# A change to a kernel

A Trainium2 kernel in raw Bass. Each change is traced through the code before it is run; then its result is given, and at the end why.

## The inputs

From the reference program:

~~~python
D_MODEL = 1024
BATCH = 1
SEQ = 2048
DEPTH = 1
HEAD_DIM = 64
ATTN_GROUPS = ((128, 1), (512, 4), (2048, 16))
N_ATTN_GROUPS = len(ATTN_GROUPS)
HEADS_PER_GROUP = 8
N_ATTN_HEADS = N_ATTN_GROUPS * HEADS_PER_GROUP
ATTN_OUT_WIDTH = HEADS_PER_GROUP * HEAD_DIM
QKV_WIDTH = 3 * N_ATTN_HEADS * HEAD_DIM
BLOCK = 128
REL_BUCKETS = 32
REL_MAX_DIST = 2048
SSM_WIDTH = D_MODEL // 2
SSM_GROUP = 16
SSM_GROUPS = SSM_WIDTH // SSM_GROUP
SSM_STATE = 64
IN_WIDTH = QKV_WIDTH + SSM_WIDTH + 2 * D_MODEL
N_EXPERTS = 32
TOP_K = 4
D_FF = D_MODEL
SWIGLU_LIMIT = 7.0
SWIGLU_ALPHA = 1.702
EPS = 1e-6
kernel_name = "hybrid_dilated_attn_s5_moe_block"
~~~

The reference program's inputs, by name, type and shape:

~~~text
x: float32 [1, 2048, 1024]
g_mix: float32 [1, 1024]
w_in: float32 [1, 1024, 7168]
q_gain: float32 [1, 3, 64]
k_gain: float32 [1, 3, 64]
rel_bias: float32 [32, 24]
ssm_a_re: float32 [1, 32, 64]
ssm_a_im: float32 [1, 32, 64]
ssm_log_dt: float32 [1, 32]
ssm_b_re: float32 [1, 32, 64, 16]
ssm_b_im: float32 [1, 32, 64, 16]
ssm_c_re: float32 [1, 32, 16, 64]
ssm_c_im: float32 [1, 32, 16, 64]
ssm_d: float32 [1, 512]
w_glu: float32 [1, 512, 512]
b_glu: float32 [1, 512]
w_attn_proj: float32 [1, 512, 1024]
w_ssm_proj: float32 [1, 512, 1024]
w_out: float32 [1, 1024, 1024]
g_ffn: float32 [1, 1024]
w_router: float32 [1, 1024, 32]
b_router: float32 [1, 32]
w_gate_up: float32 [1, 32, 1024, 2048]
b_gate_up: float32 [1, 32, 2048]
w_down: float32 [1, 32, 1024, 1024]
b_down: float32 [1, 32, 1024]
~~~

## The kernel

This version passes the check below. Parts that the changes do not touch are left out, as marked.

~~~python
from contextlib import ExitStack
import numpy as np
import concourse.bass as bass
from concourse import mybir
ALU = mybir.AluOpType
ACT = mybir.ActivationFunctionType
AX = mybir.AxisListType
F32 = mybir.dt.float32
F32R = mybir.dt.float32r
I32 = mybir.dt.int32
U32 = mybir.dt.uint32
ds = bass.ds
# ... lines 13 to 15 left out
S = 2048
NT = S // P
# ... lines 18 to 24 left out
CH = 512
NCH = S // CH
NBLK = CH // P
# ... lines 28 to 97 left out
def project(nc, x, g_row, w_in, ident, ssm, rel_bias, onehot, prm, tab_d, rows_d, rep_d, u_d, qkv_d, gate_d):
# ... lines 99 to 117 left out
    with ExitStack() as ctx:
# ... lines 119 to 158 left out
        before = [sum(k == Q for k in kinds[:n]) for n in range(len(kinds) + 1)]
# ... lines 160 to 164 left out
        with nc.Block() as block:
# ... lines 166 to 169 left out
            def _(sp):
# ... lines 171 to 180 left out
                def store(n):
# ... lines 182 to 184 left out
                    if kind == GATE:
                        f, c = divmod(t, NCH)
# ... lines 187 to 251 left out
            def _(pe):
                def turn(b):
                    pe.wait_ge(h_ready, b + 1)
                    for h in range(2):
                        if b:
                            pe.wait_ge(hl_ready, 2 * (b - 1) + h + 1)
                        for k in range(4):
                            last = pe.transpose(pt[h][:, k * P:(k + 1) * P],
                                                xt[b % XR][:, (4 * h + k) * P:(4 * h + k + 1) * P], ident[:, :])
                        last.then_inc(turned, 1)
                turn(0)
                for m, (kind, _, _) in enumerate(mats):
                    for t in range(NT):
                        n = m * NT + t
                        if m == 0 and t + 1 < NT:
                            turn(t + 1)
# ... lines 268 to 271 left out
                        for k in range(KD):
# ... lines 273 to 275 left out
                            if kind == GATE:
                                f, c = divmod(t, NCH)
# ... lines 278 to 1049 left out
                            turn_q(n + 1)
                        elif j == 2:
                            turn_k(n + 1)
                    if 0 <= step - 2 < NU:
                        turn_p(step - 2)
                    if 0 <= step - 3:
                        values(step - 3)
            @block.scalar
            def _(act):
                act.wait_ge(zeros, 2)
                def save_q(n):
                    act.wait_ge(q_turned, n + 1)
                    for e in range(2):
                        rows = slice(DH * e, DH * e + DH)
                        act.activation(qz[n % 2][rows, e:HG:2, :], qk[rows, :, :], ACT.Copy).then_inc(q_ready, 1)
                def probabilities(u):
                    n, j = divmod(u, PB)
                    off = first(n)
                    for e in range(2):
                        h = 2 * j + e
                        act.wait_ge(s_read, 2 * u + e + 1)
                        if e == 0 and u >= 3:
                            act.wait_ge(t_mm, u - 2)
                        act.activation(pp[u % 3][:, e, off:], sc[u % 3][:, e, off:], ACT.Exp, bias=ao[n % AO][:, h, DH:DH + 1],
                                       scale=-1.0, accum_out=ao[n % AO][:, h, DH + 1:DH + 2]).then_inc(p_ready, 1)
                def save_o(n):
                    act.wait_ge(pv_mm, PB * (n + 1))
                    act.activation(ao[n % AO][:, :, 0:DH], ob[n % 2][:, :].rearrange("p (h d) -> p h d", h=HG),
                                   ACT.Copy).then_inc(o_saved, 1)
                save_q(0)
                for u in range(NU):
                    n, j = divmod(u, PB)
                    probabilities(u)
                    if j == 0 and n + 1 < NBL:
                        save_q(n + 1)
                    if j == 3 and n:
                        save_o(n - 1)
                save_o(NBL - 1)
            @block.vector
            def _(dve):
                dve.wait_ge(gain_in, 64)
                dve.scalar_tensor_tensor(gains[1][:, :], gains[0][:, :], -(DH ** -0.5), gains[1][:, :], ALU.mult,
                                         ALU.mult).then_inc(gain_ready, 1)
                dve.wait_ge(gain_ready, 1)
                def save_k(n):
                    g = blocks[n][0]
                    dve.wait_ge(k_turned, n + 1)
                    dve.tensor_scalar(kT[n % 2][:, :, P:2 * P], qk[:, :, :], gains[1][:, g:g + 1], None,
                                      ALU.mult).then_inc(k_ready, 1)
                def add_bias(u):
                    n, j = divmod(u, PB)
                    off = first(n)
                    if j == 0 and blocks[n][0] != blocks[n - 1][0]:
                        dve.wait_ge(bias_in[blocks[n][0]], 16)
                    if j == 0 and n >= AO:
                        dve.wait_ge(ao_out[n % AO], 16 * (n // AO))
                    dve.wait_ge(s_mm, u + 1)
                    if u >= 3:
                        dve.wait_ge(p_ready, 2 * (u - 3) + 2)
                    for e in range(2):
                        h = 2 * j + e
                        dve.tensor_tensor_reduce(sc[u % 3][:, e, off:], sb[u % 3][:, e, off:],
                                                 bias[:, HG * blocks[n][0] + h, off:], 1.0, MASKED, ALU.add, ALU.min,
                                                 ao[n % AO][:, h, DH:DH + 1]).then_inc(s_read, 1)
                def save_p(u):
                    off = first(u // PB)
                    dve.wait_ge(t_mm, u + 1)
                    if u >= 3:
                        dve.wait_ge(pv_mm, u - 2)
                    dve.tensor_copy(ppT[u % 3][:, :, off:], tb[u % 2][:, :, off:]).then_inc(pt_ready, 1)
                save_k(0)
                for step in range(NU + 2):
                    n, j = divmod(step, PB)
                    if step < NU:
                        add_bias(step)
                    if j == 2 and n + 1 < NBL:
                        save_k(n + 1)
                    if step >= 2:
                        save_p(step - 2)
def mix(nc, ident, yT_d, att_d, gate_d, weights, b_glu, w_out, spare, mixed_d):
# ... lines 1130 to 1135 stand in the diff
        ring = [t_.sb(f"ring{r}", [P, 2, CH]) for r in range(GR)]
        gh, gl, wsh, wsl, wah, wal = weights
        bg = t_.sb("bg", [P, KA])
        a_at, c_at, m_at = KA * CH, KA * CH + 2 * NG * HG * RW, KA * CH + 2 * NG * HG * RW + 2 * AW
        y = spare[:, 0:a_at].rearrange("p (k n) -> p k n", k=KA)
        yh, yl, ah, al = ([t_.sb(f"{n}{z}", [P, KA, CH], F32R) for z in range(2)] for n in ("yh", "yl", "ah", "al"))
        sg = [t_.sb(f"sg{z}", [P, CH]) for z in range(2)]
        mx = [t_.sb(f"mx{r}", [P, CH]) for r in range(MR)]
        tb = [t_.sb(f"tb{z}", [P, CH]) for z in range(2)]
        a = [[spare[:, a_at + n * HG * RW:a_at + (n + 1) * HG * RW].rearrange("p (h w) -> p h w", h=HG)
              for n in range(z * NG, (z + 1) * NG)] for z in range(2)]
        low, den, rden = ([t_.sb(f"{n}{z}", [P, HG]) for z in range(2)] for n in ("low", "den", "rden"))
        dif, wgt, part = ([t_.sb(f"{n}{z}", [P, NG, HG]) for z in range(2)] for n in ("dif", "wgt", "part"))
        comb, (m1, m2) = ([spare[:, at + n * AW:at + (n + 1) * AW] for n in range(2)] for at in (c_at, m_at))
        pg = [t_.ps(f"g{z}") for z in range(2)]
        pt = [t_.ps(f"t{z}", (P, NFT, P)) for z in range(2)]
        po = [t_.ps(f"o{z}") for z in range(OB)]
        ring_in = [t_.sem(f"ring_in{r}") for r in range(GR)]
        a_in = [t_.sem(f"a_in{z}") for z in range(2)]
        mx_out = [t_.sem(f"mx_out{r}") for r in range(MR)]
        (bg_in, y_in, yh_ready, yl_ready, glu_mm, sig, gated, y2h_ready, y2l_ready, step, added,
         dif_ready, w_ready, combined, turned, ah_ready, al_ready, mm, weighed_a, weighed_b, mx_ready, wo_in) = t_.sems(
            "bg_in y_in yh_ready yl_ready glu_mm sig gated y2h_ready y2l_ready step added "
            "dif_ready w_ready combined turned ah_ready al_ready mm weighed_a weighed_b mx_ready wo_in")
        def flat(t):
            return t[:, :, :].rearrange("p k n -> p (k n)")
        with nc.Block() as block:
            @block.sync
            def _(sp):
                def load_gates(t):
                    c, o = divmod(t, NO)
                    r = t % GR
                    if t >= GR:
                        sp.wait_ge(weighed_a, t - GR + 1)
                        sp.wait_ge(weighed_b, t - GR + 1)
                    sp.dma_start(ring[r][:, :, :], gate_d[:, o:2 * NO:NO, c * CH:(c + 1) * CH]).then_inc(ring_in[r], 16)
                def load_y(c):
                    if c:
                        sp.wait_ge(y2l_ready, c)
                    sp.dma_start(y[:, :, :], yT_d[:, :, c * CH:(c + 1) * CH]).then_inc(y_in, 16)
                def load_att(n):
                    if n >= 2:
                        sp.wait_ge(combined, n - 1)
                    for g in range(NG):
                        sp.dma_start(a[n % 2][g][:, :, :].rearrange("p h w -> p (h w)"),
                                     att_d[g, n * P:(n + 1) * P, :]).then_inc(a_in[n % 2], 16)
                def store(t):
                    c, o = divmod(t, NO)
                    sp.wait_ge(mx_ready, t + 1)
                    sp.dma_start(mixed_d[:, o, c * CH:(c + 1) * CH], mx[t % MR][:, :]).then_inc(mx_out[t % MR], 16)
                load_y(0)
                load_att(0)
                load_att(1)
                sp.dma_start(bg[:, :], b_glu).then_inc(bg_in, 16)
                for n in range(2, NBLK + 2):
                    load_att(n)
                for t in range(GR):
                    load_gates(t)
                for c in range(NCH):
                    for o in range(NO):
                        t = c * NO + o
                        if o == 0 and c + 1 < NCH:
                            load_y(c + 1)
                        if t + GR < NCH * NO:
                            load_gates(t + GR)
                        if c == NCH - 1 and o < 4:
                            if o == 0:
                                sp.wait_ge(y2l_ready, NCH)
                                sp.wait_ge(turned, NT)
                            sp.dma_start(spare[:, 2 * o * D:2 * (o + 1) * D],
                                         w_out[:, 2 * o:2 * (o + 1), :].rearrange("p k n -> p (k n)")).then_inc(wo_in, 16)
                        if c + 1 < NCH and o < NBLK and NBLK * (c + 1) + o + 2 < NT:
                            load_att(NBLK * (c + 1) + o + 2)
                        store(t)
                sp.wait_ge(wo_in, 64)
                for r in range(MR):
                    sp.wait_ge(mx_out[r], 16 * len(range(r, NCH * NO, MR)))
            @block.tensor
            def _(pe):
                def turn(n):
                    pe.wait_ge(combined, n + 1)
                    if n >= 2:
                        pe.wait_ge(al_ready, n - 1)
                    for f in range(NFT):
                        last = pe.transpose(pt[n % 2][:, f, :], comb[n % 2][:, f * P:(f + 1) * P], ident[:, :])
                    last.then_inc(turned, 1)
                def glu(c, parts=range(KA)):
                    z = c % 2
                    pe.wait_ge(yl_ready, c + 1)
                    for f in parts:
                        if KA * c + f >= 2:
                            pe.wait_ge(sig, KA * c + f - 1)
                        for k in range(KA):
                            for w, x in ((gh, yh), (gh, yl), (gl, yh)):
                                last = pe.matmul(pg[f % 2][:, :], w[:, k, f * P:(f + 1) * P], x[z][:, k, :],
                                                 start=(k == 0 and w is gh and x is yh), stop=(k == KA - 1 and w is gl))
                        last.then_inc(glu_mm, 1)
                def product(c, o, j):
                    z, t = c % 2, c * NO + o
                    b = (2 * t + j) % OB
                    if t >= 2:
                        pe.wait_ge((weighed_b, weighed_a)[j], t - 1)
                    if o == 0:
                        pe.wait_ge(*((y2l_ready, c + 1), (al_ready, NBLK * c + NBLK))[j])
                    wh, wl, xh, xl = ((wsh, wsl, yh, yl), (wah, wal, ah, al))[j]
                    for k in range(KA):
                        for w, x in ((wh, xh), (wh, xl), (wl, xh)):
                            last = pe.matmul(po[b][:, :], w[:, k, o * P:(o + 1) * P], x[z][:, k, :],
                                             start=(k == 0 and w is wh and x is xh), stop=(k == KA - 1 and w is wl))
                    last.then_inc(mm, 1)
                glu(0, range(KA // 2))
                turn(0)
                glu(0, range(KA // 2, KA))
                turn(1)
                product(0, 0, 0)
                product(0, 1, 0)
                turn(2)
                turn(3)
                for c in range(NCH):
                    more = c + 1 < NCH
# ... lines 1256 to 1265 stand in the diff
                def split_y(c):
                    act.wait_ge(y_in, 16 * c + 16)
                    if c >= 2:
                        act.wait_ge(mm, 2 * NO * (c - 1))
                    act.activation(flat(yh[c % 2]), flat(y), ACT.Copy).then_inc(yh_ready, 1)
                def sigmoid(c, f):
                    act.wait_ge(glu_mm, KA * c + f + 1)
                    if KA * c + f >= 2:
                        act.wait_ge(gated, KA * c + f - 1)
                    act.activation(sg[f % 2][:, :], pg[f % 2][:, :], ACT.Sigmoid, bias=bg[:, f:f + 1]).then_inc(sig, 1)
                def split_gated(c):
                    act.wait_ge(gated, KA * c + KA)
                    act.activation(flat(yh[c % 2]), flat(y), ACT.Copy).then_inc(y2h_ready, 1)
                def weigh(n):
                    act.wait_ge(dif_ready, n + 1)
                    if n >= 2:
                        act.wait_ge(combined, n - 1)
                    act.activation(wgt[n % 2][:, :, :], dif[n % 2][:, :, :], ACT.Exp).then_inc(w_ready, 1)
                def save(n):
                    act.wait_ge(turned, n + 1)
                    act.activation(ah[n // NBLK % 2][:, :, n % NBLK * P:(n % NBLK + 1) * P], pt[n % 2][:, :, :],
                                   ACT.Copy).then_inc(ah_ready, 1)
                split_y(0)
                weigh(0)
                weigh(1)
                act.wait_ge(bg_in, 16)
                sigmoid(0, 0)
                sigmoid(0, 1)
                save(0)
                sigmoid(0, 2)
                sigmoid(0, 3)
                split_gated(0)
                save(1)
                weigh(2)
                weigh(3)
# ... lines 1301 to 1316 stand in the diff
                def split_y(c):
                    dve.wait_ge(yh_ready, c + 1)
                    tt(flat(yl[c % 2]), flat(y), flat(yh[c % 2]).bitcast(F32), ALU.subtract).then_inc(yl_ready, 1)
                def gate(c, f):
                    dve.wait_ge(sig, KA * c + f + 1)
                    tt(y[:, f, :], y[:, f, :], sg[f % 2][:, :], ALU.mult).then_inc(gated, 1)
                def split_gated(c):
                    dve.wait_ge(y2h_ready, c + 1)
                    tt(flat(yl[c % 2]), flat(y), flat(yh[c % 2]).bitcast(F32), ALU.subtract).then_inc(y2l_ready, 1)
                chain = Steps(dve, step)
                def compare(n):
                    z = n % 2
                    dve.wait_ge(a_in[z], 16 * NG * (n // 2) + 16 * NG)
                    m = [x[:, :, DH] for x in a[z]]
                    chain(tt(low[z][:, :], m[0], m[1], ALU.min))
                    chain(tt(low[z][:, :], low[z][:, :], m[2], ALU.min))
                    for g in range(NG):
                        last = tt(dif[z][:, g, :], low[z][:, :], m[g], ALU.subtract)
                    last.then_inc(dif_ready, 1)
                def combine(n):
                    z = n % 2
                    dve.wait_ge(w_ready, n + 1)
                    for g in range(NG):
                        last = tt(part[z][:, g, :], wgt[z][:, g, :], a[z][g][:, :, DH + 1], ALU.mult)
                    chain(last)
                    chain(tt(den[z][:, :], part[z][:, 0, :], part[z][:, 1, :], ALU.add))
                    chain(tt(den[z][:, :], den[z][:, :], part[z][:, 2, :], ALU.add))
                    chain(dve.reciprocal(rden[z][:, :], den[z][:, :]))
                    chain(tt(part[z][:, :, :], wgt[z][:, :, :], rden[z][:, :].unsqueeze(1).to_broadcast([P, NG, HG]),
                             ALU.mult))
                    def weighted(dst, g):
                        return tt(dst[:, :].rearrange("p (h d) -> p h d", h=HG), a[z][g][:, :, 0:DH],
                                  part[z][:, g, :].unsqueeze(2).to_broadcast([P, HG, DH]), ALU.mult)
                    weighted(m1, 0)
                    weighted(m2, 1)
                    if n >= 2:
                        dve.wait_ge(turned, n - 1)
                    chain(weighted(comb[z], 2))
                    tt(m1[:, :], m1[:, :], m2[:, :], ALU.add).then_inc(added, 1)
                    dve.wait_ge(added, n + 1)
                    tt(comb[z][:, :], comb[z][:, :], m1[:, :], ALU.add).then_inc(combined, 1)
                def save(n):
                    part_ = (slice(None), slice(None), slice(n % NBLK * P, (n % NBLK + 1) * P))
                    z = n // NBLK % 2
                    dve.wait_ge(ah_ready, n + 1)
                    tt(al[z][part_], pt[n % 2][:, :, :], ah[z][part_].bitcast(F32), ALU.subtract).then_inc(al_ready, 1)
                def weighed(t):
                    r = t % GR
                    dve.wait_ge(ring_in[r], 16 * (t // GR) + 16)
                    dve.wait_ge(mm, 2 * t + 1)
                    if t >= 2:
                        dve.wait_ge(mx_ready, t - 1)
                    tt(tb[t % 2][:, :], po[2 * t % OB][:, :], ring[r][:, 1, :], ALU.mult).then_inc(weighed_b, 1)
                    dve.wait_ge(mm, 2 * t + 2 if t else 3)
                    if t >= MR:
                        dve.wait_ge(mx_out[t % MR], 16 * (t // MR))
                    tt(mx[t % MR][:, :], po[(2 * t + 1) % OB][:, :], ring[r][:, 0, :], ALU.mult).then_inc(weighed_a, 1)
                split_y(0)
                compare(0)
                compare(1)
                combine(0)
                gate(0, 0)
                gate(0, 1)
                combine(1)
                gate(0, 2)
                gate(0, 3)
                save(0)
                split_gated(0)
                save(1)
                compare(2)
                compare(3)
                combine(2)
                combine(3)
                save(2)
                save(3)
# ... lines 1392 to 1406 stand in the diff
            @block.gpsimd
            def _(pool):
                t_.clear_used(pool)
                for t in range(NCH * NO):
                    pool.wait_ge(weighed_b, t + 1)
                    pool.wait_ge(weighed_a, t + 1)
                    pool.tensor_tensor(mx[t % MR][:, :], mx[t % MR][:, :], tb[t % 2][:, :], ALU.add).then_inc(mx_ready, 1)
def route(nc, x, mixed_d, w, g_row, w_router, b_router, empty_slots, ident, upper, ones, acc_d, h2_d, slots_d,
          table_d):
    with ExitStack() as ctx:
        t_ = Tools(nc, ctx, "rt")
        wh, wl = (t_.sb(n, [P, KD, D], F32R) for n in ("wh", "wl"))
        mh, ml = ([t_.sb(f"{n}{z}", [P, D], F32R) for z in range(2)] for n in ("mh", "ml"))
        gb = t_.sb("gb", [P, D])
        wr = t_.sb("wr", [P, KD, NE])
        br = t_.sb("br", [1, NE])
        xt, mt, x1, h2 = ([t_.sb(f"{n}{z}", [P, D]) for z in range(2)] for n in ("x", "m", "x1", "h2"))
        h2T = t_.sb("h2T", [P, KD, P])
        zero = t_.sb("zero", [P, D])
        junk = t_.sb("junk", [P, D])
        ss, ms, rms, rstd, top, nbest, esum, resum, tok = (t_.sb(n, [P, 1]) for n in (
            "ss", "ms", "rms", "rstd", "top", "nbest", "esum", "resum", "tok"))
        lg, mask, chosen = (t_.sb(n, [P, NE]) for n in ("lg", "mask", "chosen"))
        v8 = t_.sb("v8", [P, 8])
        i8 = t_.sb("i8", [P, 8], U32)
        idx, ex, rsel, slot = (t_.sb(n, [P, TOPK]) for n in ("idx", "ex", "rsel", "slot"))
        ecol = t_.sb("ecol", [P, NE])
        hot, rk = (t_.sb(n, [P, TOPK, NE]) for n in ("hot", "rk"))
        slot_i = [t_.sb(f"slot_i{z}", [P, TOPK], U32) for z in range(2)]
        pay = [t_.sb(f"pay{z}", [P, TOPK, 2], I32) for z in range(2)]
        cnt, two = (t_.sb(n, [P, NE]) for n in ("cnt", "two"))
        both, upto, before = (t_.sb(n, [P, 3 * NE]) for n in ("both", "upto", "before"))
        row, ei, nth, second, tail, later, last_ = (t_.sb(n, [P, 1]) for n in (
            "row", "ei", "nth", "second", "tail", "later", "last"))
        tab = t_.sb("tab", [P, TW])
        tab_i = t_.sb("tab_i", [P, TW], I32)
        po = [[t_.ps(f"o{z}{h}") for h in range(2)] for z in range(2)]
        pt = [t_.ps(f"t{h}") for h in range(2)]
        pl, pr = t_.ps("l"), t_.ps("r")
        x_in = [t_.sem(f"x_in{z}") for z in range(2)]
        x1_out = [t_.sem(f"x1_out{z}") for z in range(2)]
        h2_out = [t_.sem(f"h2_out{z}") for z in range(2)]
        tick = t_.sem("tick")
        (wh_ready, wl_ready, mh_ready, ml_ready, c_in, pre, pad_out, iot, mm, x1_ready, step, ms_ready, rms_ready, h2_ready, turned, h2T_ready, lg_mm, ex_in,
         ex_ready, mask_ready, rank_mm, rank_read, pay_ready, pay_free, sc_out, cnt_mm, fin, tab_out) = t_.sems(
            "wh_ready wl_ready mh_ready ml_ready c_in pre pad_out iot mm x1_ready step ms_ready rms_ready h2_ready turned h2T_ready lg_mm ex_in "
            "ex_ready mask_ready rank_mm rank_read pay_ready pay_free sc_out cnt_mm fin tab_out")
        rows = lambda ap, t: ap[ds(t * P, P), :]
        with nc.Block() as block:
            @block.sync
            def _(sp):
                sp.dma_start(gb[:, :], on_rows(g_row, P)).then_inc(c_in, 16)
                sp.dma_start(wr[:, :, :], w_router).then_inc(c_in, 16)
                sp.dma_start(br[:, :], on_rows(b_router, 1)).then_inc(c_in, 16)
                sp.dma_start(slots_d, empty_slots).then_inc(pre, 16)
                with sp.Fori(0, NT // 2) as i:
                    for z in range(2):
                        t = 2 * i + z
                        sp.wait_ge(h2_ready, t + 1)
                        sp.dma_start(xt[z][:, :], rows(x, t)).then_inc(x_in[z], 16)
                        sp.dma_start(mt[z][:, :].rearrange("p (k n) -> p k n", k=KD),
                                     mixed_d[:, :, ds(t * P, P)]).then_inc(x_in[z], 16)
            @block.scalar
            def _(act):
                act.sem_inc(h2T_ready, 2)
                for z in range(2):
                    act.sem_inc(x1_out[z], 16)
                    act.sem_inc(h2_out[z], 16)
                act.wait_ge(pad_out, 1)
                for g in range(NGT):
                    act.dma_start(h2_d[S + g * P:S + (g + 1) * P, :], zero[:, :]).then_inc(pre, 16)
                    act.dma_start(acc_d[S + g * P:S + (g + 1) * P, :], zero[:, :]).then_inc(pre, 16)
                def normalise(t, z):
                    act.wait_ge(ms_ready, t + 1)
                    act.activation(rms[:, :], ms[:, :], ACT.Sqrt).then_inc(rms_ready, 1)
                    act.dma_start(rows(acc_d, t), x1[z][:, :]).then_inc(x1_out[z], 16)
                    act.wait_ge(h2_ready, t + 3)
                    act.dma_start(rows(h2_d, t), h2[z][:, :]).then_inc(h2_out[z], 16)
                def save(t):
                    for h in range(2):
                        act.wait_ge(turned, 2 * t + h + 3)
                        if h == 0:
                            act.wait_ge(lg_mm, t + 1)
                        act.activation(h2T[:, 4 * h:4 * h + 4, :], pt[h][:, :].rearrange("p (k n) -> p k n", k=4),
                                       ACT.Copy).then_inc(h2T_ready, 1)
# ... lines 1492 to 1500 left out
                def tile(i, z, more):
# ... lines 1502 to 1504 left out
                    save(t + 1)
                    if more:
# ... lines 1507 to 1512 left out
                save(0)
# ... lines 1514 to 1528 left out
            def _(pe):
# ... lines 1530 to 1543 left out
                def turn(t, z):
                    pe.wait_ge(h2_ready, t + 3)
                    for h in range(2):
                        if h == 0:
                            pe.wait_ge(h2T_ready, 2 * t + 2)
                        for k in range(4):
                            last = pe.transpose(pt[h][:, k * P:(k + 1) * P],
                                                h2[z][:, (4 * h + k) * P:(4 * h + k + 1) * P], ident[:, :])
                        last.then_inc(turned, 1)
# ... lines 1553 to 1565 left out
                turn(0, 0)
                project(1, 1, 1)
                logits(0)
                with pe.Fori(0, NT // 2 - 1) as i:
                    for z in range(2):
                        t = 2 * i + z
                        project(t + 2, z, 0)
                        turn(t + 1, 1 - z)
# ... lines 1574 to 1576 left out
                turn(NT - 1, 1)
# ... lines 1578 to 1604 left out
            def _(dve):
# ... lines 1606 to 1632 left out
                def choose(t, z, chain, more=False):
# ... lines 1634 to 1651 left out
                    if more:
# ... lines 1653 to 1661 left out
                def tile(i, z, more):
# ... lines 1663 to 1665 left out
                    choose(t, z, chain, more)
# ... lines 1667 to 1724 left out
def experts(nc, ident, w_gu, b_gu, w_down, b_down, h2_d, acc_d, slots_d, table_d):
# ... lines 1726 to 1728 left out
    with ExitStack() as ctx:
# ... lines 1730 to 1763 left out
        with nc.Block() as block:
# ... lines 1765 to 1845 left out
            def _(pe):
                pe.sem_inc(down_mm, 1)
                n0, n1, n = numbers(pe)
                def turn(i, b, nb):
                    g, h = divmod(b, 2)
                    if b >= 2:
                        pe.wait_ge(xl_ready, B6 * i + b - 1)
                    for k in range(4):
                        last = pe.transpose(gu[b % 2][:, k * P:(k + 1) * P],
                                            xg[:, g, (4 * h + k) * P:(4 * h + k + 1) * P], ident[:, :])
                    last.then_inc(turned, counts_for(b, nb))
# ... lines 1857 to 1883 left out
                def tile(i, size):
# ... lines 1885 to 1892 left out
                    for g in range(ng):
                        turn(i + 1, 2 * g, 2 * ng)
                        turn(i + 1, 2 * g + 1, 2 * ng)
                        down_product(i, NF - 1, g, ng)
                pe.wait_ge(g_in, 16 * G3)
                for b in range(B6):
                    turn(0, b, B6)
# ... lines 1900 to 2098 left out
~~~

## The check

Each version is built for the chip and then run in the instruction-level simulator with its race detector on. The run must end, and the outputs must be finite and agree with the reference within bounds. A version can fail by a data race, a semaphore race, a deadlock, NaN or inf, wrong values, a read of memory that it has not written, or a refusal by the build. The simulator fills memory that was never written with NaN and refuses most reads of bytes that still belong to an earlier tile.

## Change 1, to the kernel above

~~~diff
--- before.py
+++ after.py
@@ -1130,6 +1130,7 @@
     KA = AW // P
     NO = D // P
     NG = len(GROUPS)
+    COMBINE_AT, TURN_AT, GLU_AT = (0, 2, 4, 6), (1, 3, 5, 7), 4
     GR, MR, OB = 3, 3, 4
     with ExitStack() as ctx:
         t_ = Tools(nc, ctx, "mix")
@@ -1256,10 +1257,10 @@
                     for o in range(NO):
                         if c or o >= 2:
                             product(c, o, 0)
-                        if more and 1 <= o < 1 + NBLK:
-                            turn(NBLK * (c + 1) + o - 1)
+                        if more and o in TURN_AT:
+                            turn(NBLK * (c + 1) + TURN_AT.index(o))
                         product(c, o, 1)
-                        if more and o == NBLK:
+                        if more and o == GLU_AT:
                             glu(c + 1)
             @block.scalar
             def _(act):
@@ -1301,16 +1302,19 @@
                 save(2)
                 save(3)
                 for c in range(NCH - 1):
-                    weigh(NBLK * (c + 1))
-                    for j in range(NBLK):
-                        if j + 1 < NBLK:
-                            weigh(NBLK * (c + 1) + j + 1)
-                        save(NBLK * (c + 1) + j)
-                        if j == 1:
-                            split_y(c + 1)
+                    n = NBLK * (c + 1)
+                    weigh(n)
+                    split_y(c + 1)
+                    weigh(n + 1)
+                    save(n)
+                    weigh(n + 2)
+                    save(n + 1)
                     for f in range(KA):
                         sigmoid(c + 1, f)
                     split_gated(c + 1)
+                    save(n + 2)
+                    weigh(n + 3)
+                    save(n + 3)
             @block.vector
             def _(dve):
                 tt = dve.tensor_tensor
@@ -1392,15 +1396,16 @@
                 for c in range(NCH):
                     more = c + 1 < NCH
                     for o in range(NO):
-                        if more and o == 3:
+                        if more and o == 1:
                             split_y(c + 1)
-                        if more and o < NBLK:
-                            compare(NBLK * (c + 1) + o)
-                            combine(NBLK * (c + 1) + o)
+                        if more and o in COMBINE_AT:
+                            n = NBLK * (c + 1) + COMBINE_AT.index(o)
+                            compare(n)
+                            combine(n)
                         weighed(c * NO + o)
-                        if more and 1 <= o < 1 + NBLK:
-                            save(NBLK * (c + 1) + o - 1)
-                        if more and o == NBLK + 1:
+                        if more and o in TURN_AT:
+                            save(NBLK * (c + 1) + TURN_AT.index(o))
+                        if more and o == GLU_AT + 1:
                             for f in range(KA):
                                 gate(c + 1, f)
                             split_gated(c + 1)
~~~

### Trace

1. The hunks, in order.
 - Constants: `COMBINE_AT=(0,2,4,6)`, `TURN_AT=(1,3,5,7)`, `GLU_AT=4`. Here KA=4, NO=8, NBLK=4, NCH=4, NT=16, GR=MR=3.
 - PE loop: `turn` moves from o=1..4 to o=1,3,5,7. `glu(c+1)` stays at o=4. Touches `pt`, `pg`, `turned`, `glu_mm`.
 - ACT loop: `split_y(c+1)` moves up, and two saves and one weigh move behind the sigmoids and `split_gated`. Touches `yh`, `wgt`, `ah`, `yh_ready`, `w_ready`, `ah_ready`, `sig`, `y2h_ready`.
 - DVE loop: `split_y` from o=3 to o=1, compare/combine to o=0,2,4,6, `save` to o=1,3,5,7, gates still at o=5. Touches `yl`, `al`, `comb`, `combined`, `al_ready`, `gated`.

2. Constants. They are plain tuples and an int, and the index sets have four entries each, so blocks 4(c+1)..4(c+1)+3 are each visited once on PE and on DVE. No allocation changes.

3. PE, c=0, blocks 4..7. `turn(n)` waits `combined >= n+1` and `al_ready >= n-1`.
 - o=1: turn(4) needs combined 5 and al_ready 3. DVE does combine(4) at o=0, and al_ready is already 4 from the prologue.
 - o=3: turn(5) needs combined 6 (combine(5), DVE o=2) and al_ready 4.
 - o=5: turn(6) needs combined 7 (combine(6), DVE o=4) and al_ready 5 (save(4), DVE o=1).
 - o=7: turn(7) needs combined 8 and al_ready 6.
 The `al_ready` wait also protects `pt[n%2]`: DVE save(n-2) follows ACT save(n-2) through `ah_ready`, so both readers of the bank are finished. The order of the products is unchanged, so the `mm` numbering in `weighed` still fits.

4. Can `split_y(1)` overwrite something live, now that it is early? Its source `y` is filled by `load_y(1)`, which waits `y2l_ready >= 1`; DVE `split_gated(0)` posts that after waiting for the ACT reader. ACT `split_y` waits `y_in >= 32`. At c=0 `yh[1]` has had no earlier use. In a later trip, `split_y(2)` in the c=1 pass waits `mm >= 16`, which is all of chunk 0's products. The DVE version waits `yh_ready >= 3`, which comes after that wait, so `yl[0]` is free too. The last trip, `split_y(3)`, waits `mm >= 32` and covers chunk 1. No race in that move.

5. Does SP block, since its `load_att` schedule was left at o=0..3? At c=0:
 - o=0: load_att(6) waits combined 5, DVE o=0. Then store(0).
 - o=1: load_att(7) waits combined 6, now DVE o=2. DVE needs only weighed(0) and weighed(1) before it, whose rings 0 and 1 were loaded in advance. Then store(1).
 - o=2: load_gates(5) needs weighed_a 3. load_att(8) waits combined 7, DVE o=4. The preceding weighed(3) needs gates 3, requested at SP o=0, and `mx_out[0] >= 16` from store(0). Both exist. Then store(2).
 - o=3: load_gates(6) needs weighed_a 4. load_att(9) waits combined 8, which is combine(7) at DVE o=6. Before it, weighed(4) and weighed(5) need gates 4 and 5 and stores 1 and 2, all ahead of this wait on SP.
 SP alone creates no cycle; its waits depend only on DVE reaching o=6.

6. Small ACT/DVE exchanges. weigh(4) waits dif_ready 5 and combined 3. weigh(5) waits dif_ready 6, posted by compare(5) at DVE o=2. Between these, DVE passes weighed(0), split_y(1) (yh_ready 2), weighed(1) and save(4). DVE save(4) at o=1 waits `ah_ready >= 5`, and ACT save(4) sits after `weigh(n + 1)`, which is weigh(5). So there is a question: does DVE o=1 need ACT save(4), while ACT needs compare(5) from DVE o=2?

7. Follow that question. ACT order after the edit: weigh(4), split_y(1), weigh(5), save(4), weigh(6), save(5). `weigh(5)` begins with `act.wait_ge(dif_ready, n + 1)`, that is dif_ready >= 6. The posts to `dif_ready` come one per `compare`: the prologue's compare(0..3) gives 4, compare(4) at o=0 gives 5, and the sixth is compare(5).
 DVE order: o=0 compare(4), combine(4), weighed(0); o=1 split_y(1), weighed(1), `save(NBLK * (c + 1) + TURN_AT.index(o))` = save(4); o=2 compare(5). save(4) begins `dve.wait_ge(ah_ready, n + 1)`, so ah_ready >= 5. After the prologue ah_ready is 4; the fifth comes only from ACT save(4), behind weigh(5).
 The loop closes: ACT stands at dif_ready 5 < 6, DVE at ah_ready 4 < 5. Both engines execute their streams in order, and no other instruction increments either semaphore. In the old order compare(5), at o=1, preceded DVE save(4), so ACT's early weigh(5) was satisfiable.

8. Is there a further cycle at the gates? DVE at o=5 runs save(6) first, waiting `ah_ready >= 7`, and only then gate(1,0..3). ACT has save(6) after all four sigmoids and `split_gated(1)`. sigmoid(1,2) waits `gated >= 5`, while the prologue left gated at 4. gate(1,0) is behind save(6). That is a second circular wait, independent of the first, and it would catch the program even if the first were absent.

9. What do the others do after step 7? PE can run turn(4), then turn(5) needs combined 6, which never comes; SP sits at load_att(7) for the same count. Pool waits for weighed_b 3. Nothing frees ACT or DVE.

10. Could a race be met before the stall? Up to there the new accesses are compare/combine(4), weigh(4), split_y(1) and turn(4). `dif[0]` is rewritten after combine(2) waited w_ready 3, so weigh(2) had read it. `wgt[0]` is guarded by combined 3. `comb[0]` is guarded by `dve.wait_ge(turned, n - 1)` = 3, that is turn(2) done. `a[0]` for block 4 waits a_in[0] >= 144, which needs all three of its loads. Operand types and engines are as in the helpers, which did not change, so no build rule is touched.

11. Weighing: two circular waits between ACT and DVE, both fixed by program order on the first loop trip, so certain on every schedule. The first met is dif_ready 6 against ah_ready 5, in the mix stage at c=0. No race or refusal was found ahead of it. The forecast is that the run stops with engines waiting on each other.

Verdict before the run: it deadlocks (chance of passing: 2 in 100).

### Result

The version deadlocked.

~~~text
DeadlockException: Deadlock detected!
simulate(): machine quiescent with 17 timeline(s) still parked — deadlock:
  core 0 I-17296: parked on SemWait { wait: SyncWait { sync_type: semaphore, id: 237, ant_name: Some("mix_combined"), wait_mode: sem_ge_imm, wait_value: Some(6), wait_reg: None }, receive_overhead_ns: 0 }
  core 0 I-17660: parked on SemWait { wait: SyncWait { sync_type: semaphore, id: 237, ant_name: Some("mix_combined"), wait_mode: sem_ge_imm, wait_value: Some(6), wait_reg: None }, receive_overhead_ns: 12 }
  core 0 I-18672: parked on SemWait { wait: SyncWait { sync_type: semaphore, id: 235, ant_name: Some("mix_dif_ready"), wait_mode: sem_ge_imm, wait_value: Some(6), wait_reg: None }, receive_overhead_ns: 4 }
  core 0 I-18954: parked on SemWait { wait: SyncWait { sync_type: semaphore, id: 239, ant_name: Some("mix_ah_ready"), wait_mode: sem_ge_imm, wait_value: Some(5), wait_reg: None }, receive_overhead_ns: 7 }
[cut]
~~~

## Trying a fix

Step 7 found it: ACT parks at `mix_dif_ready` 6 (`weigh(5)`), DVE at `mix_ah_ready` 5 (`save(4)`), and both `mix_combined` 6 waits are downstream. `weigh(n + 2)` before `save(n + 1)` repeats the slip. Step 8's gate cycle also needs DVE's gates ahead of `save(n + 2)`.

~~~diff
--- before.py
+++ after.py
@@ -1306,8 +1306,8 @@
                     weigh(n)
                     split_y(c + 1)
+                    save(n)
                     weigh(n + 1)
-                    save(n)
+                    save(n + 1)
                     weigh(n + 2)
-                    save(n + 1)
                     for f in range(KA):
                         sigmoid(c + 1, f)
@@ -1404,10 +1404,10 @@
                             combine(n)
                         weighed(c * NO + o)
-                        if more and o in TURN_AT:
-                            save(NBLK * (c + 1) + TURN_AT.index(o))
                         if more and o == GLU_AT + 1:
                             for f in range(KA):
                                 gate(c + 1, f)
                             split_gated(c + 1)
+                        if more and o in TURN_AT:
+                            save(NBLK * (c + 1) + TURN_AT.index(o))
             @block.gpsimd
             def _(pool):
~~~

ACT now saves each block before weighing the next, as DVE does. The gates precede DVE `save(n + 2)`, so ACT can finish its sigmoids and `split_gated` first. PE's `glu` at o=4 needs only the first two sigmoids of the new chunk, and they wait for no later turn. Counts, buffers and their guards stay the same. The remaining risk is a cycle in a later chunk through SP's loads, but these need DVE only up to o=6. Chance of passing: 94 in 100.

The patched version passed the check.

The pass shows that the two hunks together remove the deadlock (not run on a chip); neither was run alone. The patch cures it and keeps the spacing, but gives up ACT's `weigh` ahead of the preceding `save`. "also needs DVE's gates ahead" is too strong: by the code, ACT's `save(n + 2)` between the second and third sigmoids would also break the gate cycle, since `glu` needs only two new sigmoids.

## Why change 1 failed

Each engine's stream meets its waits in order, so a post must come ahead of any wait on its own engine that cannot be met until that post is made. Before the change the next compare and all four ACT saves of a chunk came early enough for that.

The same rule covers the later pair: `weigh(6)` needs compare(6) at o=4, while DVE save(5) at o=3 needs ACT save(5), which stood behind `weigh(6)`.

The rule comes from the code: the Trainium skill's pages "PSUM — Partial Sum Buffer" and "Debugging Trainium Hangs" call the ScalarE and VectorE queues strict FIFO and name unsatisfiable waits as a cause of hangs. A chip would hang too (not run).

The trace in hindsight. The forecast was right. Steps 6 and 7 decided it, and their 6 against 5 and 5 against 4 recount correctly. Step 11 is false in "two circular waits between ACT and DVE": there are three. The missed one sets `dif_ready` 7 against `ah_ready` 6. Step 8's fault is real by the code (`gated` 5 against `ah_ready` 7), though not run alone; the patched version lacks it, since its gates precede save(6). But step 8 is false in saying that it would catch the program with only the first absent: ACT would stop at weigh(6), ahead of the sigmoids. Step 5 is false in "DVE needs only weighed(0) and weighed(1) before it": save(4) also lies before combine(5), as step 6 then saw. Step 9's places for PE and SP agree with the message. The deciding waits and posts are all printed; the definitions of `P`, `D`, `AW`, `GROUPS` and `Steps` are in left-out lines, so the sizes of step 1 and the 144 of step 10 rest on values inferred from the inputs.

To carry over. When steps of two engines are re-spaced, write both in-order streams side by side and check that each post precedes, on its own engine, every wait that cannot be met until that post is made. After finding one cycle, repeat this for each later pair, since the same reordering can hold several.
